# Even layer: order of the pooling tiles, and interleaving of attention heads with the output projection

A Trainium2 kernel in Tile, reviewed for correctness before it was run.

## The reference

~~~python
import math
import jax
import jax.numpy as jnp
from jax import lax
import numpy as np
D_MODEL = 1024
BATCH = 1
SEQ = 512
DEPTH = 2
CHUNK = 64
QBLK = 128
POOL_WINDOWS = (2, 4, 8, 16)
POOL_GROUP = D_MODEL // 8
POOL_WIDTH = POOL_GROUP * len(POOL_WINDOWS)
DSA_HEADS = 8
DSA_HEAD_DIM = D_MODEL // 16
DSA_WIDTH = DSA_HEADS * DSA_HEAD_DIM
KV_RANK = D_MODEL // 8
IDX_HEADS = 4
IDX_DIM = D_MODEL // 16
TOPK_MAX = 256
MIX_WIDTH = POOL_WIDTH + DSA_WIDTH
EVEN_SPLITS = (POOL_WIDTH,
               POOL_WIDTH + DSA_WIDTH,
               POOL_WIDTH + DSA_WIDTH + KV_RANK,
               POOL_WIDTH + DSA_WIDTH + KV_RANK + IDX_HEADS * IDX_DIM,
               POOL_WIDTH + DSA_WIDTH + KV_RANK + IDX_HEADS * IDX_DIM + IDX_DIM)
EVEN_IN = EVEN_SPLITS[-1] + IDX_HEADS
GDN_HEADS = 8
GDN_HEAD_DIM = D_MODEL // GDN_HEADS
GDN_WIDTH = GDN_HEADS * GDN_HEAD_DIM
SHORT_CONV = 4
ODD_SPLITS = (3 * GDN_WIDTH, 4 * GDN_WIDTH, 4 * GDN_WIDTH + GDN_HEADS)
ODD_IN = 4 * GDN_WIDTH + 2 * GDN_HEADS
D_FF = (8 * D_MODEL // 3) // 128 * 128
FFN_CONV = 3
DEEPNORM_ALPHA = (2 * DEPTH) ** 0.25
DEEPNORM_BETA = (8 * DEPTH) ** -0.25
LN_EPS = 1e-5
RMS_EPS = 1e-6
N_EVEN = (DEPTH + 1) // 2
N_ODD = DEPTH // 2
kernel_name = 'hybrid_pool_dsa_gdn_convffn_trunk'
def layer_norm(x, g, b):
    xf = x.astype(jnp.float32)
    mu = xf.mean(-1, keepdims=True)
    var = jnp.square(xf - mu).mean(-1, keepdims=True)
    return ((xf - mu) * lax.rsqrt(var + LN_EPS) * g + b).astype(x.dtype)
def rms_norm(x, g):
    xf = x.astype(jnp.float32)
    return (xf * lax.rsqrt(jnp.mean(xf * xf, -1, keepdims=True) + RMS_EPS) * g).astype(x.dtype)
def l2_norm(x):
    xf = x.astype(jnp.float32)
    return xf * lax.rsqrt(jnp.sum(xf * xf, -1, keepdims=True) + RMS_EPS)
def causal_dwconv(x, w):
    k = w.shape[0]
    return lax.conv_general_dilated(
        x, w[:, None, :], window_strides=(1,), padding=[(k - 1, 0)],
        dimension_numbers=('NWC', 'WIO', 'NWC'), feature_group_count=x.shape[-1])
def adaln_post_norm(x, c, mod_w, mod_b, ln_g, ln_b, sublayer):
    mod = jax.nn.silu(c) @ mod_w + mod_b
    shift, scale, gate = jnp.split(mod[:, None, :], 3, axis=-1)
    y = sublayer(x * (1.0 + scale) + shift)
    return layer_norm(DEEPNORM_ALPHA * x + gate * y, ln_g, ln_b)
def pool_mixer(u, w_pool, scale):
    b, s, _ = u.shape
    ug = u.reshape(b, s, len(POOL_WINDOWS), POOL_GROUP)
    cs = jnp.pad(jnp.cumsum(ug.astype(jnp.float32), axis=1), ((0, 0), (1, 0), (0, 0), (0, 0)))
    t = jnp.arange(1, s + 1)
    means = []
    for gi, win in enumerate(POOL_WINDOWS):
        lo = jnp.maximum(t - win, 0)
        cnt = (t - lo).astype(jnp.float32)
        means.append((cs[:, 1:, gi] - cs[:, lo, gi]) / cnt[None, :, None])
    pooled = jnp.stack(means, axis=2).astype(u.dtype) - ug
    y = jnp.einsum('bsgc,gcd->bsgd', pooled, w_pool)
    return y.reshape(b, s, POOL_WIDTH) * scale
def dsa_attention(q, ckv, q_idx, k_idx, w_idx, w_uk, w_uv):
    b, s, h, dh = q.shape
    topk = min(TOPK_MAX, s // 4)
    nblk = s // QBLK
    q_lat = jnp.einsum('bshd,hrd->bshr', q, w_uk)
    w_idx = w_idx * (IDX_HEADS ** -0.5 * IDX_DIM ** -0.5)
    key_chunk = jnp.arange(s) // CHUNK
    def blocks(t):
        return jnp.moveaxis(t.reshape((b, nblk, QBLK) + t.shape[2:]), 1, 0)
    def attend(args):
        ql, qi, wi, pos = args
        qchunk = pos // CHUNK
        rel = jax.nn.relu(jnp.einsum('bthd,bsd->bths', qi, k_idx).astype(jnp.float32))
        score = jnp.einsum('bths,bth->bts', rel, wi.astype(jnp.float32))
        adm = key_chunk[None, :] <= qchunk[:, None]
        score = jnp.where(adm[None], score, -jnp.inf)
        _, sel = lax.top_k(score, topk)
        kv_sel = jax.vmap(lambda cb, ib: cb[ib])(ckv, sel)
        valid = (sel // CHUNK) <= qchunk[None, :, None]
        logits = jnp.einsum('bthr,btkr->bthk', ql, kv_sel).astype(jnp.float32) * dh ** -0.5
        logits = jnp.where(valid[:, :, None, :], logits, -jnp.inf)
        p = jax.nn.softmax(logits, axis=-1).astype(kv_sel.dtype)
        return jnp.einsum('bthk,btkr->bthr', p, kv_sel)
    qpos = jnp.arange(s).reshape(nblk, QBLK)
    o = lax.map(attend, (blocks(q_lat), blocks(q_idx), blocks(w_idx), qpos))
    o = jnp.moveaxis(o, 0, 1).reshape(b, s, h, KV_RANK)
    return jnp.einsum('bshr,hrd->bshd', o, w_uv)
def pool_dsa_mixer(h, w_in, pool_w, pool_scale, kv_norm, w_uk, w_uv, w_out):
    b, s, _ = h.shape
    proj = h @ w_in
    u, q, ckv, qi, ki, wi = jnp.split(proj, EVEN_SPLITS, axis=-1)
    y_pool = pool_mixer(u, pool_w, pool_scale)
    y_dsa = dsa_attention(q.reshape(b, s, DSA_HEADS, DSA_HEAD_DIM), rms_norm(ckv, kv_norm),
                          qi.reshape(b, s, IDX_HEADS, IDX_DIM), ki, wi, w_uk, w_uv)
    y = jnp.concatenate([y_pool, y_dsa.reshape(b, s, DSA_WIDTH)], axis=-1)
    return y @ w_out
def gated_delta_rule(q, k, v, beta, g):
    b, s, h, dk = q.shape
    dv = v.shape[-1]
    n = s // CHUNK
    def to_chunks(t):
        t = t.astype(jnp.float32).reshape((b, n, CHUNK, h) + t.shape[3:])
        return jnp.moveaxis(t, 3, 1)
    q, k, v, beta, g = [to_chunks(t) for t in (q, k, v, beta, g)]
    q = q * dk ** -0.5
    gc = jnp.cumsum(g, axis=-1)
    ar = jnp.arange(CHUNK)
    strict = ar[:, None] > ar[None, :]
    incl = ar[:, None] >= ar[None, :]
    diff = gc[..., :, None] - gc[..., None, :]
    dec_strict = jnp.where(strict, jnp.exp(jnp.where(strict, diff, 0.0)), 0.0)
    dec_incl = jnp.where(incl, jnp.exp(jnp.where(incl, diff, 0.0)), 0.0)
    kb = k * beta[..., None]
    a = jnp.einsum('bhncd,bhnsd->bhncs', kb, k) * dec_strict
    eye = jnp.eye(CHUNK, dtype=jnp.float32)
    t_mat = lax.linalg.triangular_solve(a + eye, jnp.broadcast_to(eye, a.shape),
                                        left_side=True, lower=True, unit_diagonal=True)
    u = t_mat @ (v * beta[..., None])
    w = t_mat @ (kb * jnp.exp(gc)[..., None])
    attn = jnp.einsum('bhncd,bhnsd->bhncs', q, k) * dec_incl
    q_dec = q * jnp.exp(gc)[..., None]
    k_dec = k * jnp.exp(gc[..., -1:] - gc)[..., None]
    chunk_decay = jnp.exp(gc[..., -1])
    xs = tuple(jnp.moveaxis(t, 2, 0) for t in (q_dec, k_dec, u, w, attn, chunk_decay))
    def step(state, inp):
        qd, kd, uc, wc, at, cd = inp
        v_new = uc - wc @ state
        o = qd @ state + at @ v_new
        state = state * cd[..., None, None] + jnp.swapaxes(kd, -1, -2) @ v_new
        return state, o
    s0 = jnp.zeros((b, h, dk, dv), jnp.float32)
    _, o = lax.scan(step, s0, xs)
    return jnp.transpose(o, (1, 0, 3, 2, 4)).reshape(b, s, h, dv)
def gdn_mixer(h, w_in, conv_w, a_log, dt_bias, out_norm, w_out):
    b, s, _ = h.shape
    proj = h @ w_in
    qkv, gate, beta_raw, a_raw = jnp.split(proj, ODD_SPLITS, axis=-1)
    qkv = jax.nn.silu(causal_dwconv(qkv, conv_w))
    q, k, v = [t.reshape(b, s, GDN_HEADS, GDN_HEAD_DIM) for t in jnp.split(qkv, 3, axis=-1)]
    beta = jax.nn.sigmoid(beta_raw.astype(jnp.float32))
    g = -jnp.exp(a_log.astype(jnp.float32)) * jax.nn.softplus(a_raw.astype(jnp.float32) + dt_bias)
    o = gated_delta_rule(l2_norm(q), l2_norm(k), v, beta, g)
    o = rms_norm(o, out_norm) * jax.nn.silu(gate.reshape(b, s, GDN_HEADS, GDN_HEAD_DIM).astype(jnp.float32))
    return o.reshape(b, s, GDN_WIDTH).astype(h.dtype) @ w_out
def conv_ffn(h, w_up, conv_w, conv_b, w_down):
    up = causal_dwconv(h @ w_up, conv_w) + conv_b
    a, v = jnp.split(up, 2, axis=-1)
    return (jax.nn.silu(a) * v) @ w_down
def setup_inputs(seed: int = 0) -> dict:
    key = jax.random.key(seed)
    keys = iter(jax.random.split(key, 64))
    def nrm(shape, std):
        return std * jax.random.normal(next(keys), shape, jnp.float32)
    d = D_MODEL
    ne, no, nl = N_EVEN, N_ODD, DEPTH
    mod_std = 0.5 * d ** -0.5
    x = nrm((BATCH, SEQ, d), 1.0)
    c = nrm((BATCH, d), 1.0)
    e_mod_w = nrm((ne, d, 3 * d), mod_std)
    e_mod_b = nrm((ne, 3 * d), 0.01)
    e_w_in = nrm((ne, d, EVEN_IN), d ** -0.5)
    e_pool_w = nrm((ne, len(POOL_WINDOWS), POOL_GROUP, POOL_GROUP), POOL_GROUP ** -0.5)
    e_pool_scale = 1.0 + nrm((ne, POOL_WIDTH), 0.1)
    e_kv_norm = 1.0 + nrm((ne, KV_RANK), 0.05)
    e_w_uk = nrm((ne, DSA_HEADS, KV_RANK, DSA_HEAD_DIM), KV_RANK ** -0.5)
    e_w_uv = nrm((ne, DSA_HEADS, KV_RANK, DSA_HEAD_DIM), KV_RANK ** -0.5)
    e_w_out = nrm((ne, MIX_WIDTH, d), DEEPNORM_BETA * MIX_WIDTH ** -0.5)
    e_ln_g = 1.0 + nrm((ne, d), 0.05)
    e_ln_b = nrm((ne, d), 0.01)
    o_mod_w = nrm((no, d, 3 * d), mod_std)
    o_mod_b = nrm((no, 3 * d), 0.01)
    o_w_in = nrm((no, d, ODD_IN), d ** -0.5)
    o_conv_w = nrm((no, SHORT_CONV, 3 * GDN_WIDTH), SHORT_CONV ** -0.5)
    o_a_log = jnp.log(1.0 + 15.0 * jax.random.uniform(next(keys), (no, GDN_HEADS), jnp.float32))
    dt = jnp.exp(jax.random.uniform(next(keys), (no, GDN_HEADS), jnp.float32,
                                    math.log(1e-3), math.log(1e-1)))
    o_dt_bias = dt + jnp.log(-jnp.expm1(-dt))
    o_out_norm = 1.0 + nrm((no, GDN_HEAD_DIM), 0.05)
    o_w_out = nrm((no, GDN_WIDTH, d), DEEPNORM_BETA * GDN_WIDTH ** -0.5)
    o_ln_g = 1.0 + nrm((no, d), 0.05)
    o_ln_b = nrm((no, d), 0.01)
    f_mod_w = nrm((nl, d, 3 * d), mod_std)
    f_mod_b = nrm((nl, 3 * d), 0.01)
    f_w_up = nrm((nl, d, 2 * D_FF), d ** -0.5)
    f_conv_w = nrm((nl, FFN_CONV, 2 * D_FF), FFN_CONV ** -0.5)
    f_conv_b = nrm((nl, 2 * D_FF), 0.01)
    f_w_down = nrm((nl, D_FF, d), DEEPNORM_BETA * D_FF ** -0.5)
    f_ln_g = 1.0 + nrm((nl, d), 0.05)
    f_ln_b = nrm((nl, d), 0.01)
    return {'x': x, 'c': c,
            'e_mod_w': e_mod_w, 'e_mod_b': e_mod_b, 'e_w_in': e_w_in, 'e_pool_w': e_pool_w,
            'e_pool_scale': e_pool_scale, 'e_kv_norm': e_kv_norm, 'e_w_uk': e_w_uk, 'e_w_uv': e_w_uv,
            'e_w_out': e_w_out, 'e_ln_g': e_ln_g, 'e_ln_b': e_ln_b,
            'o_mod_w': o_mod_w, 'o_mod_b': o_mod_b, 'o_w_in': o_w_in, 'o_conv_w': o_conv_w,
            'o_a_log': o_a_log, 'o_dt_bias': o_dt_bias, 'o_out_norm': o_out_norm, 'o_w_out': o_w_out,
            'o_ln_g': o_ln_g, 'o_ln_b': o_ln_b,
            'f_mod_w': f_mod_w, 'f_mod_b': f_mod_b, 'f_w_up': f_w_up, 'f_conv_w': f_conv_w,
            'f_conv_b': f_conv_b, 'f_w_down': f_w_down, 'f_ln_g': f_ln_g, 'f_ln_b': f_ln_b}
def reference(x, c, e_mod_w, e_mod_b, e_w_in, e_pool_w, e_pool_scale, e_kv_norm, e_w_uk, e_w_uv,
              e_w_out, e_ln_g, e_ln_b, o_mod_w, o_mod_b, o_w_in, o_conv_w, o_a_log, o_dt_bias,
              o_out_norm, o_w_out, o_ln_g, o_ln_b, f_mod_w, f_mod_b, f_w_up, f_conv_w, f_conv_b,
              f_w_down, f_ln_g, f_ln_b):
    for layer in range(DEPTH):
        i = layer // 2
        if layer % 2 == 0:
            mixer = lambda h: pool_dsa_mixer(h, e_w_in[i], e_pool_w[i], e_pool_scale[i], e_kv_norm[i],
                                             e_w_uk[i], e_w_uv[i], e_w_out[i])
            x = adaln_post_norm(x, c, e_mod_w[i], e_mod_b[i], e_ln_g[i], e_ln_b[i], mixer)
        else:
            mixer = lambda h: gdn_mixer(h, o_w_in[i], o_conv_w[i], o_a_log[i], o_dt_bias[i],
                                        o_out_norm[i], o_w_out[i])
            x = adaln_post_norm(x, c, o_mod_w[i], o_mod_b[i], o_ln_g[i], o_ln_b[i], mixer)
        ffn = lambda h: conv_ffn(h, f_w_up[layer], f_conv_w[layer], f_conv_b[layer], f_w_down[layer])
        x = adaln_post_norm(x, c, f_mod_w[layer], f_mod_b[layer], f_ln_g[layer], f_ln_b[layer], ffn)
    return x
_drawn_inputs = setup_inputs
def setup_inputs(seed=0):
    import zlib
    import numpy as np
    out = dict(_drawn_inputs(seed))
    spreads = {}
    factors = {'e_mod_b': 8.0,
     'e_pool_scale': 7.636,
     'e_kv_norm': 8.0,
     'e_w_uk': 5.031,
     'e_ln_b': 5.7,
     'o_mod_b': 8.0,
     'o_a_log': 8.0,
     'o_dt_bias': 2.685,
     'o_out_norm': 8.0,
     'o_ln_b': 5.658,
     'f_mod_b': 8.0,
     'f_conv_b': 8.0,
     'f_ln_b': 3.76}
    for name, (base, spread) in spreads.items():
        noise = np.random.default_rng([zlib.crc32(name.encode()), seed]).standard_normal(out[name].shape)
        drawn = base * np.exp(spread * noise) if base else spread * noise
        out[name] = jnp.asarray(drawn.astype(out[name].dtype))
    for name, factor in factors.items():
        out[name] = (out[name] * factor).astype(out[name].dtype)
    return out
~~~

## The kernel before

This version passed the check below.

Parts that the change does not touch are left out, as marked.

~~~python
import math
from contextlib import ExitStack
import concourse.bass as bass
import concourse.tile as tile
from concourse import bass_utils, mybir
from concourse.masks import make_identity, make_lower_triangular, make_upper_triangular
from concourse._compat import with_exitstack
F32 = mybir.dt.float32
F32R = mybir.dt.float32r
AF = mybir.ActivationFunctionType
ALU = mybir.AluOpType
P = 128
S = 512
D = 1024
NB = S // P
KC = D // P
DFF = 2688
NF = DFF // P
ALPHA = 4.0 ** 0.25
LN_EPS = 1e-5
RMS_EPS = 1e-6
class Trunk:
    def __init__(self, ctx, tc, a, out, subs):
        self.tc, self.nc, self.a, self.out, self.subs = tc, tc.nc, a, out, subs
        pool = lambda name, **k: ctx.enter_context(tc.tile_pool(name=name, **k))
        self.const = pool("const", bufs=1)
        self.sm = pool("small", bufs=2)
        self.big = pool("big", bufs=1)
        self.psum = pool("psum", bufs=5, space=bass.MemoryType.PSUM)
        self.dram = pool("scratch", bufs=1, space=bass.MemoryType.DRAM)
        self.uid = 0
        self.started = None
        self.hold = None
        self.gens = []
        self.parts = {}
        self.turns = {}
        self.made = None
        self.ahead = None
        self.gate_d = self.dram.tile([1, D], F32, name="gate_d")
    def nm(self, s):
        self.uid += 1
        return f"{s}_{self.uid}"
    def after(self, inst, prev):
        self.tc.add_manual_dep(inst.ins, prev.ins.name, mybir.DependencyInfo(mybir.DependencyClass.NoSync, mybir.DependencyReason.DATA), reason="order")
    def behind(self, inst, prev):
        self.tc.add_manual_dep(inst.ins, prev.ins.name, mybir.DependencyInfo(mybir.DependencyClass.Sync, mybir.DependencyReason.DATA), reason="order")
    def go(self, gen, rate=1):
        item = [gen, rate]
        self.gens.append(item)
        return item
    def pump(self, n=1):
        for _ in range(n):
            for item in list(self.gens):
                for _ in range(item[1]):
                    if next(item[0], self) is self:
                        self.gens.remove(item)
                        break
    def drain(self):
        while self.gens:
            self.pump()
    BUFS = {"wr": 3, "wh": 5, "wl": 5, "h4": 8, "g4": 14, "t": 5, "c": 5, "x": 4, "xn": 2, "gate": 1, "mr": 2, "acc": 1}
    def b(self, tag, shape, dt=F32):
        return self.big.tile(shape, dt, tag=tag, name=self.nm(tag), bufs=self.BUFS[tag])
    def s(self, shape, tag, dt=F32, bufs=2):
        return self.sm.tile(shape, dt, tag=tag, name=self.nm(tag), bufs=bufs)
    def ps(self, tag="chain"):
        return self.psum.tile([P, 512], F32, tag=tag, name=self.nm(tag), bufs={"main": 4, "chain": 3, "side": 1}[tag])
    def split(self, src, shape, htag, ltag, lo_eng=None):
        nc = self.nc
        hi, lo = self.b(htag, shape, F32R), self.b(ltag, shape, F32R)
        nc.scalar.activation(hi, src, AF.Copy)
        (lo_eng or nc.vector).tensor_tensor(lo, src, hi.bitcast(F32), op=ALU.subtract)
        return hi, lo
    def mm3(self, ps, l, r, start, stop):
        mm = self.nc.tensor.matmul
        inst = mm(ps, l[0], r[0], start=start, stop=False)
        mm(ps, l[0], r[1], start=False, stop=False)
        mm(ps, l[1], r[0], start=False, stop=stop)
        return inst
    def raw_w(self, src, c0, n=P):
        raw = self.b("wr", [P, KC, n])
        self.nc.sync.dma_start(raw, src[:, c0:c0 + n].rearrange("(k p) n -> p k n", p=P))
        return raw
    def load_w(self, src, c0, n=P, lo_eng=None, tags=("wh", "wl")):
        return self.split(self.raw_w(src, c0, n), [P, KC, n], *tags, lo_eng)
    def load_rows(self, src, r0, tags=("wh", "wl"), lo_eng=None):
        raw = self.b("wr", [P, D])
        self.nc.sync.dma_start(raw, src[r0:r0 + P, :])
        return self.split(raw, [P, D], *tags, lo_eng)
    FIRST = 5
    ORDER = [(t[0], int(t[1])) for t in ("g0 g1 g2 g3 g4 k0 k1 k2 k3 k4 k5 k6 k7 q0 q1 q2 q3 g5 "
                                         "q4 q5 q6 q7 v0 v1 v2 v3 v4 v5 v6 v7 g6 g7").split()]
    QUIET = [("q", 4), ("q", 5), ("q", 6), ("q", 7)]
    YS = [("v", 0), ("v", 2), ("v", 4), ("v", 6)]
    def tiles(self, kind):
        if kind == "f":
            return [(n * P, P) for f in range(NF) for n in (f, NF + f)]
        if kind == "o":
            col = {"g": 3 * D, "k": D, "q": 0, "v": 2 * D}
            return [(4 * D, 16)] + [(col[k] + n * P, P) for k, n in self.ORDER]
        return [(1152, P), (1280, P), (1408, 68), (1024, P)] + [(512 + j * P, P) for j in range(4)] + [(j * P, P) for j in (3, 2, 1, 0)]
    def prefetch(self, i, lo_eng=None):
        self.pre = []
        if i < len(self.subs):
            kind, l = self.subs[i]
            src = self.a[{"e": "e_w_in", "o": "o_w_in", "f": "f_w_up"}[kind]][l]
            self.pre = [self.load_w(src, *t, lo_eng) for t in self.tiles(kind)[:self.FIRST]]
    TURN = {0: 2, 2: 3}
    def proj(self, ps, w, h, cols=slice(0, S), ks=range(KC)):
        for k in ks:
            inst = self.mm3(ps[:, cols], [t[:, k, :] for t in w], [t[k // 2][:, k % 2, cols] for t in h], k == 0, k == KC - 1)
        return inst
    def projs(self, src, tiles, h, start=None, lo_eng=None):
        nc = self.nc
        first = self.FIRST if start is None else 4
        ws, pss = [], []
        if start is None:
            ws = self.pre
            pss = [self.ps("main" if n < 4 else "side") for n in range(first)]
            for n, (t, w, p) in enumerate(zip(tiles, ws, pss)):
                inst = self.proj(p[:t[1]], w, h, slice(0, S // 2))
                if n in self.TURN:
                    self.after(self.turns[self.TURN[n]], inst)
            self.turns = {}
        else:
            done = [0] * first
            made = 0
            next(start)
            for b, nk in enumerate(self.BLOCKS):
                made += nk
                for t in tiles[len(ws):min(first, len(ws) + 2)]:
                    ws.append(self.load_w(src, *t, nc.gpsimd))
                    pss.append(self.ps("main" if len(pss) < 4 else "side"))
                todo = list(enumerate(zip(tiles, ws, pss)))
                late = b == len(self.BLOCKS) - 2
                if late:
                    next(start)
                for n, (t, w, p) in todo:
                    self.proj(p[:t[1]], w, h, ks=range(done[n], made))
                    done[n] = made
                if not late and b + 1 < len(self.BLOCKS):
                    next(start)
        AHEAD, ROOM = 2, int(self.kind == "o")
        eng = lambda n: lo_eng[n] if isinstance(lo_eng, list) else lo_eng
        ahead = [self.load_w(src, *t, eng(first + n)) for n, t in enumerate(tiles[first:first + AHEAD])]
        raws = [self.raw_w(src, *t) for t in tiles[first + AHEAD:first + AHEAD + ROOM]]
        for t, w, p in zip(tiles, ws, pss):
            if start is None:
                self.proj(p[:t[1]], w, h, slice(S // 2, S))
            yield p[:t[1]]
        for n in range(first, len(tiles)):
            m = tiles[n][1]
            p = self.ps("main")
            self.proj(p[:m], ahead.pop(0), h)
            if n + AHEAD + ROOM < len(tiles):
                raws.append(self.raw_w(src, *tiles[n + AHEAD + ROOM]))
            if raws:
                raw = raws.pop(0)
                ahead.append(self.split(raw, list(raw.shape), "wh", "wl", eng(n + AHEAD)))
            yield p[:m]
    def load_x(self, tb, t, c):
        self.nc.sync.dma_start(t, self.a["x"][0, tb * P:(tb + 1) * P, c])
        return t
    def columns(self, parts, name):
        nc = self.nc
        st = self.s([P, P], "stage")
        inst = nc.gpsimd.memset(st, 0.0)
        if self.started is not None:
            self.after(inst, self.started)
        r = 0
        for ap, n in parts:
            nc.sync.dma_start(st[r:r + n, :], ap)
            r += n
        p = self.ps()
        nc.tensor.transpose(p[:, :P], st, self.ident)
        o = self.const.tile([P, r], F32, name=name)
        nc.vector.tensor_copy(o[:, :r], p[:, :r])
        return o
    def setup(self):
        nc, a, c = self.nc, self.a, self.const
        self.xs = [self.b("x", [P, D]) for _ in range(NB)]
        self.ident = c.tile([P, P], F32, name="ident")
        make_identity(nc, self.ident)
        self.junk = c.tile([P, P], F32, name="junk")
        nc.vector.memset(self.junk, 1.0)
        self.ones = c.tile([P, P], F32R, name="ones")
        nc.vector.tensor_copy(self.ones, self.junk)
        self.mhalf = c.tile([P, 32], F32, name="mhalf")
        nc.vector.memset(self.mhalf, -0.5)
        self.cs = self.columns([(a["c"][0].rearrange("(k p) -> k p", p=P), KC)], "cs")
        nc.scalar.activation(self.cs[:, :KC], self.cs[:, :KC], AF.Silu)
        kind, l = self.subs[0]
        self.pc0 = self.columns([(a[kind + "_mod_b"][l, 0:2 * D].rearrange("(r p) -> r p", p=P), 16)], "pc0")
        nc.vector.tensor_scalar(self.pc0[:, KC:], self.pc0[:, KC:], 1.0, None, op0=ALU.add)
    def params(self):
        a = self.a
        parts = []
        for i, (kind, l) in enumerate(self.subs):
            parts.append((a[kind + "_mod_b"][l, 0:2 * D].rearrange("(r p) -> r p", p=P), 16))
            parts.append((a[kind + "_ln_g"][l].rearrange("(r p) -> r p", p=P), 8))
            parts.append((a[kind + "_ln_b"][l].rearrange("(r p) -> r p", p=P), 8))
        self.pc = self.columns(parts, "pc")
    def mod_acc(self, i, j, tag=None, into="acc"):
        nc = self.nc
        kind, l = self.subs[i]
        w = self.a[kind + "_mod_w"][l]
        kind = self.kind
        tag = tag or ("g4" if kind == "f" else "mr")
        if into == "acc":
            acc = self.b("acc", [P, D])
            parts = [acc[:, q * 512:(q + 1) * 512] for q in range(2)]
        else:
            parts = [self.b(into, [P, 512]) for _ in range(2)]
        for k in range(KC):
            c = self.cs[:, k:k + 1]
            whole = tag == "g4"
            for q, part in enumerate([acc] if whole else parts):
                n = D if whole else 512
                raw = self.b(tag, [P, n])
                nc.sync.dma_start(raw, w[k * P:(k + 1) * P, j * D + q * n:j * D + (q + 1) * n])
                if kind == "e":
# ... lines 222 to 250 left out
    def mod_gb(self, i, sums=(None, None)):
# ... lines 252 to 254 left out
        G = self.s([P, KC], "G")
        nc.vector.tensor_scalar(G, sc, 1.0, None, op0=ALU.add)
        B = sh
        if i > 0:
            c0 = 32 * (i - 1) + 16
            B = self.s([P, KC], "B")
# ... lines 261 to 264 left out
    def mod_gate(self, i, keep=False):
# ... lines 266 to 272 left out
        g = None if keep else self.b("gate", [P, D])
        for q, part in enumerate(parts):
            hi, lo = self.b("mr", [P, 512], F32R), self.b("mr", [P, 512], F32R)
            nc.scalar.activation(hi, part, AF.Copy)
# ... lines 277 to 314 left out
    def make_h(self, tb, xn, h):
        nc = self.nc
        G, B = self.GB
# ... lines 318 to 335 left out
    BLOCKS = (2, 2, 1, 1, 1, 1)
    def start(self, h):
# ... lines 338 to 340 left out
        k0 = 0
        for b, nk in enumerate(self.BLOCKS):
            n = nk * P
            cs = slice(k0 * P, k0 * P + n)
            for tb, x in enumerate(self.xs):
                nc.sync.dma_start(x[:, cs], self.a["x"][0, tb * P:(tb + 1) * P, cs])
            accs = {}
# ... lines 348 to 432 left out
    def affine(self, i):
        if i > 0:
            self.load_ln(i - 1, "gate", "acc")
            for n, x in enumerate(self.xs):
                inst = self.nc.gpsimd.tensor_tensor(x, x, self.lng, op=ALU.mult)
                if n == 0:
# ... lines 439 to 442 left out
    def ffn(self, i, l, h):
# ... lines 444 to 446 left out
        gs = [self.b("g4", [P, 2, S]) for _ in range((NF + 1) // 2)]
        side = self.go(self.side(i), 2)
        av = []
        tiles = self.tiles("f")
        for (c0, _), p in zip(tiles, self.projs(a["f_w_up"][l], tiles, h, self.begin)):
# ... lines 452 to 458 left out
            if len(av) == 2:
# ... lines 460 to 463 left out
                if self.before_o(i):
                    side[1] = 2 + f % 2
                self.pump()
        self.drain()
        hn = self.new_h() if i + 1 < len(self.subs) else None
        pss = [[self.ps(("chain", "side", "main")[max(0, 2 * tb + q - 2) if 2 * tb + q < 4 else 2]) for q in range(2)] for tb in range(NB)]
        LAST = 5
# ... lines 471 to 474 left out
        if self.before_o(i) and i + 2 < len(self.subs):
            self.go(self.sums(i + 2))
        for j in range(len(gs)):
            n = min(2, NF - 2 * j)
            tag = ("wh", "wl") if j == 0 else ("h4", "h4") if j < len(gs) - 3 else ("g4", "g4")
            g = self.split(gs[j][:, :n, :], [P, n, S], *tag)
            for f in range(2 * j, 2 * j + n):
                w = self.load_rows(a["f_w_down"][l], f * P, ("wh", "wl") if f <= NF - LAST else ("g4", "g4"))
                if f < NF - LAST:
                    for tb in range(NB):
                        for q in range(2):
                            mms(tb, q, f, w, g)
                    self.pump()
                else:
                    late.append((f, w, g))
# ... lines 490 to 501 left out
    def run(self):
        self.setup()
        h = self.new_h()
        for i, (kind, l) in enumerate(self.subs):
            self.begin = self.start(h) if i == 0 else None
            self.kind = kind
# ... lines 508 to 510 left out
    def out_proj(self, i, wsrc, lhs):
# ... lines 512 to 534 left out
        for tb in (2, 3):
            pss[tb] = [self.ps("main") for _ in range(2)]
            for q in range(2):
                for n, f in enumerate(order):
                    inst = mms(tb, q, f, f == order[0], f == order[-1])
                    if (tb, q, n) in ((2, 1, 4), (3, 0, 6)):
# ... lines 541 to 576 left out
    def even(self, i, l, h):
        nc, a = self.nc, self.a
        mm, tr = nc.tensor.matmul, nc.tensor.transpose
        NEG = -1e30
        PAD = 16
# ... lines 582 to 613 left out
        def scores():
# ... lines 615 to 618 left out
            for tb in range(1, NB):
# ... lines 620 to 630 left out
                    else:
                        nc.vector.scalar_tensor_tensor(acc, r[:, :n], s, acc, op0=ALU.mult, op1=ALU.add)
                nc.vector.memset(acc[:64, n - 64:n], NEG)
                if tb == 1:
                    self.go(topk())
                yield
        ck = self.b("g4", [P, 2, S])
        ckn, cknT = ck[:, 0, :].rearrange("p (j r) -> p j r", r=P), ck[:, 1, :]
        ct = self.b("t", [P, S])
        nc.scalar.activation(ct, next(out), AF.Copy)
        def latent():
            p = self.ps()
            ss = self.s([P, NB], "ss")
            for tb in range(NB):
                c = slice(tb * P, (tb + 1) * P)
                tr(p[:, c], ct[:, c], self.ident)
            for tb in range(NB):
                c = slice(tb * P, (tb + 1) * P)
                nc.scalar.activation(self.junk, p[:, c], AF.Square, accum_out=ss[:, tb:tb + 1])
            nc.vector.tensor_scalar(ss, ss, 1.0 / P, RMS_EPS, op0=ALU.mult, op1=ALU.add)
            nc.gpsimd.tensor_tensor(ss, ss, self.mhalf[:, :NB], op=ALU.pow)
            for tb in range(NB):
                nc.vector.scalar_tensor_tensor(ckn[:, tb, :], p[:, tb * P:(tb + 1) * P], ss[:, tb:tb + 1], kvn, op0=ALU.mult, op1=ALU.mult)
            yield
            p = self.ps()
            for tb in range(NB):
                tr(p[:, tb * P:(tb + 1) * P], ckn[:, tb, :], self.ident)
            nc.scalar.activation(cknT, p, AF.Copy)
        qT = [self.b("g4", [P, 2, S]) for _ in range(2)]
        wv = self.b("g4", [P, 8, 64])
        wp = self.b("xn", [P, 4, P])
        nc.sync.dma_start(wp, a["e_pool_w"][l].rearrange("g c d -> c g d"))
        wk = self.b("xn", [P, 8, 64])
        nc.sync.dma_start(wk, a["e_w_uk"][l].rearrange("h r d -> r h d"))
        nc.sync.dma_start(wv, a["e_w_uv"][l].rearrange("h r d -> r h d"))
        def keys():
            for j in range(4):
                p = self.ps()
                mm(p, wk[:, 2 * j:2 * j + 2, :], cknT, start=True, stop=True)
                nc.scalar.activation(kT[j // 2][:, j % 2, :], p, AF.Copy)
                yield
            for tb in range(NB):
                p = self.ps()
                mm(p, cknT[:, tb * P:(tb + 1) * P], wv, start=True, stop=True)
                nc.scalar.activation(vs[tb // 2][:, tb % 2, :], p, AF.Copy)
                yield
        self.go(scores())
        self.go(latent())
        self.go(self.side(i), 2)
        kT, vs = ([self.b("x", [P, 2, S]) for _ in range(2)] for _ in range(2))
        for j in range(4):
            if j == 1:
                self.go(keys(), 2)
            nc.scalar.activation(qT[j // 2][:, j % 2, :], next(out), AF.Copy)
            self.pump()
        yh = [self.b("g4", [P, 2, S], F32R) for _ in range(4)]
        yl = [self.b("g4", [P, 2, S], F32R) for _ in range(4)]
        TT = ("main", "chain", "chain", "chain")
        LT = ("main", "main", "chain", "chain")
        def attend(tb, j, gap):
            n = (tb + 1) * P
            cols = slice(tb * P, n)
            both = 2 * n <= S
            lgs = self.b("h4", [P, 2, n])
            ps = [self.ps(LT[tb])[:, :n] for _ in range(2)]
            for e in range(2):
                r = slice(64 * e, 64 * e + 64)
                mm(ps[e], qT[j // 2][r, j % 2, cols], kT[j // 2][r, j % 2, :n], start=True, stop=True)
            for e in range(2):
                lg = lgs[:, e, :]
                mx = self.s([P, 2], "mx", bufs=12)
                nc.vector.tensor_tensor_reduce(lg, ps[e], mb[tb], -0.125, 3e38, op0=ALU.add, op1=ALU.min, accum_out=mx[:, 0:1])
                nc.scalar.activation(lg, lg, AF.Exp, bias=mx[:, 0:1], scale=-1.0, accum_out=mx[:, 1:2])
                nc.vector.reciprocal(mx[:, 1:2], mx[:, 1:2])
                nc.gpsimd.tensor_scalar(lg, lg, mx[:, 1:2], 1.0, op0=ALU.mult, op1=ALU.mult)
            for _ in range(gap):
                yield
            pT = self.b("h4", [P, tb + 1, 2, P])
            ps = [self.ps(TT[tb]) for _ in range(1 if both else 2)]
            for e in range(2):
                for c in range(tb + 1):
                    c0 = c * P + (e * n if both else 0)
                    tr(ps[0 if both else e][:, c0:c0 + P], lgs[:, e, c * P:(c + 1) * P], self.ident)
            if both:
                nc.scalar.activation(pT, ps[0][:, :2 * n].rearrange("p (e c t) -> p c e t", e=2, t=P), AF.Copy)
            else:
                for e in range(2):
                    nc.scalar.activation(pT[:, :, e, :], ps[e][:, :n].rearrange("p (c t) -> p c t", t=P), AF.Copy)
            yield
            p = self.ps()[:, :P]
            for e in range(2):
                hd = 2 * j + e
                for c in range(tb + 1):
                    mm(p[64 * e:64 * e + 64, :], vs[c // 2][:, c % 2, hd * 64:(hd + 1) * 64], pT[:, c, e, :], start=c == 0, stop=c == tb)
            hi, lo = yh[2 + j // 2][:, j % 2, cols], yl[2 + j // 2][:, j % 2, cols]
            nc.scalar.activation(hi, p, AF.Copy)
            nc.vector.tensor_tensor(lo, p, hi.bitcast(F32), op=ALU.subtract)
        def pooled(gi, p):
            u = self.b("g4", [P, PAD + S])
            nc.gpsimd.memset(u[:, :PAD], 0.0)
            nc.scalar.activation(u[:, PAD:], p, AF.Copy)
            src = u
            for st in range(gi + 1):
                lag = 1 << st
                dst = self.b("g4", [P, PAD + S])
                nc.gpsimd.memset(dst[:, :lag], 0.0)
                nc.gpsimd.tensor_tensor(dst[:, lag:], src[:, lag:], src[:, :PAD + S - lag], op=ALU.add)
                src = dst
            w = 2 << gi
            m = self.b("t", [P, S])
            nc.vector.scalar_tensor_tensor(m, src[:, PAD:], 1.0 / w, u[:, PAD:], op0=ALU.mult, op1=ALU.subtract)
            nc.vector.tensor_tensor(m[:, :w - 1], src[:, PAD:PAD + w - 1], inv[:, :w - 1], op=ALU.mult)
            nc.vector.tensor_tensor(m[:, :w - 1], m[:, :w - 1], u[:, PAD:PAD + w - 1], op=ALU.subtract)
            for _ in range(3):
                yield
            p = self.ps()
            mm(p, wp[:, gi, :], m, start=True, stop=True)
            hi, lo = yh[gi // 2][:, gi % 2, :], yl[gi // 2][:, gi % 2, :]
            nc.scalar.activation(hi, p, AF.Copy, scale=psc[:, gi:gi + 1])
            nc.vector.scalar_tensor_tensor(lo, p, psc[:, gi:gi + 1], hi.bitcast(F32), op0=ALU.mult, op1=ALU.subtract)
        for j, gi in enumerate((3, 2, 1, 0)):
            self.go(pooled(gi, next(out)))
            self.pump()
            if j > 0:
                self.go(attend(0, j - 1, 2))
        self.go(attend(0, 3, 2))
        for j in range(4):
            self.go(attend(1, j, 2))
            self.pump()
        first = self.out_proj2(i, a["e_w_out"][l], lambda tb, f: [t[f // 2][:, f % 2, tb * P:(tb + 1) * P] for t in (yh, yl)],
                               lambda tb: self.load_x(tb, self.b("t", [P, 512]), slice(0, 512)))
        for n in range(8):
            self.go(attend(2 + n // 4, n % 4, 2))
            self.pump()
            for _ in range(2):
                next(first)
        for n in range(4):
            self.pump()
            for _ in range(2):
                next(first)
        self.drain()
        self.xs = [self.b("x", [P, D]) for _ in range(NB)]
        for tb, x in enumerate(self.xs):
            c = slice(512, D)
            self.load_x(tb, x[:, c], c)
        for _ in first:
            pass
        return self.hn
    def odd(self, i, l, h):
        nc, a = self.nc, self.a
        win = a["o_w_in"][l]
        H = 8
        mm, tr = nc.tensor.matmul, nc.tensor.transpose
        def k1(name, n=P):
            return self.s([P, n], name, bufs=1)
        def bc(ap, n):
            return ap.unsqueeze(2).to_broadcast([P, ap.shape[1], n])
        def over(ap, m):
            return ap.unsqueeze(1).to_broadcast([P, m, ap.shape[1]])
        up, low = k1("up"), k1("low")
        make_upper_triangular(nc, up, 1.0)
        make_lower_triangular(nc, low, 1.0, diag=False)
        cw = self.columns([(a["o_conv_w"][l].rearrange("k (n p) -> (k n) p", p=P), 96), (a["o_out_norm"][l:l + 1, :], 1)], "ocw")
        dtb, alg = k1("dtb", H), k1("alg", H)
        nc.sync.dma_start(dtb, a["o_dt_bias"][l:l + 1, :].partition_broadcast(P))
        nc.sync.dma_start(alg, a["o_a_log"][l:l + 1, :].partition_broadcast(P))
        NH = NB * H
        z, e = k1("z", 64), k1("e", 64)
        beta, t1, t2, t3, g, gc = (k1(n, NH) for n in ("beta", "t1", "t2", "t3", "g", "gc"))
        ex = k1("ex", 3 * NH)
        eg, er, el = ex[:, :NH], ex[:, NH:2 * NH], ex[:, 2 * NH:]
        ssk, ssq = k1("ssk", NH), k1("ssq", NH)
        rk, c2, br2, rb, fq = (k1(n, NH) for n in ("rk", "c2", "br2", "rb", "fq"))
        hcol = lambda t, hd: t.rearrange("p (t h) -> p t h", h=H)[:, :, hd]
        th = lambda t: t.rearrange("p (t h) -> p t h", h=H)
        v4 = lambda p: p.rearrange("p (t s) -> p t s", s=P)
        pc = lambda t, n: t[:, n * P:(n + 1) * P]
        dram = lambda name, shape: self.dram.tile(shape, F32, name=name)
        a_d, x_d, xt_d = dram("a_d", [H, NB, P, P]), dram("x_d", [NB, NH, 32, 32]), dram("xt_d", [NB, NH, 32, 32])
        vb_d, kd_d, at_d = (dram(n, [NB, P, D]) for n in ("vb_d", "kd_d", "at_d"))
        og_d = dram("og_d", [H, P, S])
        put = lambda d, hd, t: nc.sync.dma_start(d[:, :, hd * P:(hd + 1) * P].rearrange("t p d -> p t d"), t)
        def gate(hd, p):
            gt = self.b("t", [P, S])
            inst = nc.scalar.activation(gt, p, AF.Silu)
            if self.exp is not None:
                self.after(inst, self.exp)
            nc.sync.dma_start(og_d[hd], gt)
            return inst
        def scalars(ba, silu):
            p = self.ps()
            for tb in range(NB):
                tr(p[:, 16 * tb:16 * tb + 16], ba[:, tb * P:(tb + 1) * P], self.ident[:16, :16])
            p4 = p[:, :64].rearrange("p (t x h) -> p t x h", x=2, h=H)
            z4 = z.rearrange("p (x t h) -> p t x h", x=2, h=H)
            nc.vector.tensor_copy(z4[:, :, 0, :], p4[:, :, 0, :])
            nc.vector.tensor_tensor(z4[:, :, 1, :], p4[:, :, 1, :], over(dtb, NB), op=ALU.add)
            bz, az, be, ae = z[:, :NH], z[:, NH:], e[:, :NH], e[:, NH:]
            nc.vector.scalar_tensor_tensor(e, z, -1.0, z, op0=ALU.mult, op1=ALU.min)
            inst = nc.scalar.activation(e, e, AF.Exp)
            self.after(inst, silu)
            self.exp = nc.scalar.activation(alg, alg, AF.Exp)
            self.after(self.exp, inst)
            nc.vector.tensor_scalar(t1, ae, 2.0, None, op0=ALU.add)
            nc.vector.reciprocal(t1, t1)
            nc.vector.tensor_tensor(t1, t1, ae, op=ALU.mult)
            nc.vector.tensor_tensor(t2, t1, t1, op=ALU.mult)
            nc.vector.tensor_scalar(t3, t2, 1.0 / 17, None, op0=ALU.mult)
            for n in (15, 13, 11, 9, 7, 5, 3):
                nc.vector.scalar_tensor_tensor(t3, t3, 1.0 / n, t2, op0=ALU.add, op1=ALU.mult)
            nc.vector.scalar_tensor_tensor(t3, t3, 1.0, t1, op0=ALU.add, op1=ALU.mult)
            nc.vector.tensor_scalar(az, az, 0.0, None, op0=ALU.max)
            nc.vector.scalar_tensor_tensor(t3, t3, 2.0, az, op0=ALU.mult, op1=ALU.add)
            nc.vector.scalar_tensor_tensor(th(g), th(t3), -1.0, over(alg, NB), op0=ALU.mult, op1=ALU.mult)
            yield
            p = self.ps()
            for tb in range(NB):
                mm(pc(p, tb)[:H], g[:, tb * H:(tb + 1) * H], up, start=True, stop=True)
            for t in self.rows:
                t.append(self.b("c", [H, S], F32R))
            rh, rl = (t[0] for t in self.rows)
            nc.scalar.activation(rh, p[:H], AF.Copy)
            nc.vector.tensor_tensor(rl, p[:H], rh.bitcast(F32), op=ALU.subtract)
            p = self.ps()
            for n, m in enumerate((up, low, self.ones.bitcast(F32))):
                mm(p[:, NH * n:NH * n + NH], m, g, start=True, stop=True)
            nc.vector.tensor_copy(gc, p[:, :NH])
            inst = nc.scalar.activation(ex, p[:, :3 * NH], AF.Exp)
            self.after(inst, silus[-1])
            self.exp = inst
            nc.vector.tensor_scalar(t1, bz, 0.0, None, op0=ALU.is_ge)
            nc.vector.tensor_tensor(beta, t1, be, op=ALU.max)
            nc.vector.tensor_scalar(t1, be, 1.0, None, op0=ALU.add)
            nc.vector.reciprocal(t1, t1)
            nc.vector.tensor_tensor(beta, beta, t1, op=ALU.mult)
        def decays(heads):
            for hd in heads:
                p = self.ps()
                for n, r in enumerate(self.rows):
                    mm(p, sel[:, hd, :], r[0], start=n == 0, stop=n == 1)
                nc.vector.tensor_tensor(v4(p), v4(p), bc(hcol(gc, hd), P), op=ALU.subtract)
                nc.scalar.activation(p, p, AF.Abs)
                inst = nc.scalar.activation(dec(hd), v4(p), AF.Exp, scale=-1.0)
                self.after(inst, self.exp)
                self.exp = inst
        def conv(c0, p, out=None):
            n = c0 // P
            t = self.b("t", [P, S])
            nc.scalar.activation(t, p, AF.Identity, scale=cw[:, 72 + n:73 + n])
            for k in (1, 2, 3):
                nc.vector.scalar_tensor_tensor(t[:, k:], p[:, :S - k], cw[:, 24 * (3 - k) + n:24 * (3 - k) + n + 1], t[:, k:], op0=ALU.mult, op1=ALU.add)
            late.append(lambda: nc.scalar.activation(t if out is None else out, t, AF.Silu))
            return t
        def silu():
            for fn in late:
# ... lines 886 to 1018 left out
        E = mybir.EngineType
        with self.tc.manual_schedule(engines={E.PE, E.Activation, E.DVE}):
# ... lines 1021 to 1023 left out
            for kind, hd in self.ORDER:
                p = next(out)
                if kind == "g":
# ... lines 1027 to 1030 left out
                    elif hd == 4:
                        for _ in todo:
                            pass
                        self.go(self.side(i))
                elif kind == "k":
                    conv(D + hd * P, p, kh(hd))
                    if hd < 3:
                        decays(range(3 * hd, min(H, 3 * hd + 3)))
                    self.go(k_chain(hd))
                elif kind == "q":
                    if hd % 2 == 0:
                        qT += pairs(1)
                    conv(hd * P, p, qh(hd))
                    self.go(q_chain(hd))
                    if hd == 3:
                        self.go(invert())
                    if hd == 7:
                        nc.vector.scalar_tensor_tensor(c2, br2, -1.0, eg, op0=ALU.mult, op1=ALU.mult)
                else:
                    self.go(v_chain(hd, conv(2 * D + hd * P, p)))
                    if hd == 3:
                        nc.vector.tensor_scalar(fq, fq, P ** -0.5, None, op0=ALU.mult)
                if (kind, hd) in self.YS:
                    self.go(y_chain(self.YS.index((kind, hd))))
                self.pump()
                if (kind, hd) not in self.ORDER[5:7]:
                    silu()
# ... lines 1058 to 1066 left out
        def step(tb, grp, vb, kd, at):
# ... lines 1068 to 1074 left out
            if tb > 0:
                p = ps()
                for n, hd in enumerate(hs):
                    mm(pc(p, n), kh(hd)[:, cs], st[:, n, :], start=True, stop=True)
                for n, hd in enumerate(hs):
                    nc.vector.scalar_tensor_tensor(R[:, n, :], pc(p, n), col(c2, hd), R[:, n, :], op0=ALU.mult, op1=ALU.add)
                p = ps()
                o = self.b("c", [P, 4, P])
                for n, hd in enumerate(hs):
                    mm(pc(p, n), qh(hd)[:, cs], st[:, n, :], start=True, stop=True)
                for n, hd in enumerate(hs):
                    nc.scalar.activation(o[:, n, :], pc(p, n), AF.Copy, scale=col(eg, hd))
                yield
            p = ps()
            for n, hd in enumerate(hs):
                mm(pc(p, n), Y(hd)[:, tb, :], R[:, n, :], start=True, stop=True)
            vp = self.b("c", [P, 4, P])
            nc.scalar.activation(vp, v4(p), AF.Copy)
            yield
            if tb < NB - 1:
                p = ps()
                for n, hd in enumerate(hs):
                    mm(pc(p, n), kd[:, hd, :], vp[:, n, :], start=True, stop=True)
                for n, hd in enumerate(hs):
                    if tb > 0:
                        nc.vector.scalar_tensor_tensor(st[:, n, :], st[:, n, :], col(el, hd), pc(p, n), op0=ALU.mult, op1=ALU.add)
                if tb == 0:
                    nc.vector.tensor_copy(st, v4(p))
            p = ps()
            for n, hd in enumerate(hs):
                mm(pc(p, n), at[:, hd, :], vp[:, n, :], start=True, stop=True)
            if tb > 0:
# ... lines 1107 to 1136 left out
        nxt = ld(0)
        steps = KC
        for tb in range(NB):
            vb, kd, at, og = nxt
# ... lines 1141 to 1143 left out
            for _ in range(3 if tb else 2):
                for gen in gens:
                    next(gen)
                    self.pump()
                    if 1 in ys and steps > 3:
                        steps -= 1
                        next(first)
            self.go(out_norm(tb, vb, og))
        for _ in range(steps):
            next(first)
            self.pump()
        self.drain()
        for _ in first:
            pass
        return self.hn
_INS = ["x", "c", "e_mod_w", "e_mod_b", "e_w_in", "e_pool_w", "e_pool_scale", "e_kv_norm", "e_w_uk", "e_w_uv", "e_w_out",
# ... lines 1160 to 1164 left out
def kernel(**inputs):
# ... lines 1166 to 1170 left out
    for name in _INS:
        arr = _np.ascontiguousarray(inputs[name])
        arrays[f"in_{name}_dram"] = arr
        aps[name] = nc.dram_tensor(f"in_{name}_dram", arr.shape, mybir.dt.from_np(arr.dtype), kind="ExternalInput").ap()
    out = nc.dram_tensor("out_0_dram", (1, S, D), F32, kind="ExternalOutput").ap()
# ... lines 1176 to 1180 left out
~~~

## The change

The change lets the even layer's output projection start earlier. The pooling groups are projected and mixed in the order 1, 0, 3, 2, so the first contraction rows of `yh`/`yl` are ready sooner. The attention heads of token block 0 are launched one per pooling tile. The heads of blocks 1 to 3 then share one twelve-trip loop, in which `out_proj2` advances slowly at first and faster later, so the tensor engine has projection work while the softmax chains run.

~~~diff
--- before.py
+++ after.py
@@ -97,9 +97,9 @@
             return [(n * P, P) for f in range(NF) for n in (f, NF + f)]
         if kind == "o":
             col = {"g": 3 * D, "k": D, "q": 0, "v": 2 * D}
             return [(4 * D, 16)] + [(col[k] + n * P, P) for k, n in self.ORDER]
-        return [(1152, P), (1280, P), (1408, 68), (1024, P)] + [(512 + j * P, P) for j in range(4)] + [(j * P, P) for j in (3, 2, 1, 0)]
+        return [(1152, P), (1280, P), (1408, 68), (1024, P)] + [(512 + j * P, P) for j in range(4)] + [(j * P, P) for j in (1, 0, 3, 2)]
     def prefetch(self, i, lo_eng=None):
         self.pre = []
         if i < len(self.subs):
             kind, l = self.subs[i]
@@ -747,23 +747,18 @@
             mm(p, wp[:, gi, :], m, start=True, stop=True)
             hi, lo = yh[gi // 2][:, gi % 2, :], yl[gi // 2][:, gi % 2, :]
             nc.scalar.activation(hi, p, AF.Copy, scale=psc[:, gi:gi + 1])
             nc.vector.scalar_tensor_tensor(lo, p, psc[:, gi:gi + 1], hi.bitcast(F32), op0=ALU.mult, op1=ALU.subtract)
-        for j, gi in enumerate((3, 2, 1, 0)):
+        for j, gi in enumerate((1, 0, 3, 2)):
             self.go(pooled(gi, next(out)))
             self.pump()
-            if j > 0:
-                self.go(attend(0, j - 1, 2))
-        self.go(attend(0, 3, 2))
-        for j in range(4):
-            self.go(attend(1, j, 2))
-            self.pump()
+            self.go(attend(0, j, 2))
         first = self.out_proj2(i, a["e_w_out"][l], lambda tb, f: [t[f // 2][:, f % 2, tb * P:(tb + 1) * P] for t in (yh, yl)],
                                lambda tb: self.load_x(tb, self.b("t", [P, 512]), slice(0, 512)))
-        for n in range(8):
-            self.go(attend(2 + n // 4, n % 4, 2))
+        for n, steps in enumerate((0, 1, 1, 1, 1, 1, 1, 2, 2, 2, 2, 2)):
+            self.go(attend(1 + n // 4, n % 4, 2))
             self.pump()
-            for _ in range(2):
+            for _ in range(steps):
                 next(first)
         for n in range(4):
             self.pump()
             for _ in range(2):
~~~

## The check

The check is the build for the chip, then a run in the instruction-level simulator with its race detector on. The run must end, and the outputs must be finite and agree with the reference within bounds. The ways it can end:

A. it passes
B. a data race: two accesses to the same memory (SBUF, PSUM or DRAM) that nothing orders, a PSUM bank conflict among them
C. a semaphore race: a wait that different increments can meet, or an increment or clear that is not ordered with a wait and can change what the wait sees
D. deadlock or hang: instructions wait on each other for ever, whether the build finds the cycle, the simulator stops, or the run times out
E. NaN or inf turns up in an output or on the way
F. wrong values: finite, but they differ from the reference by more than the check allows
G. a read of memory that was never written or still holds another tile's data, or an access out of bounds
H. the build refuses the kernel: no space, an operand or instruction that the hardware rules do not allow, or a check of the builder such as low-precision accumulation
I. the chip stops the program with an error

## The review, before the run

**Tile order.** `tiles("e")` now ends `(1, 0, 3, 2)` and the loop enumerates the same tuple. Each `next(out)` therefore feeds the right `gi`, `wp[:, gi, :]`, `psc` and `yh[gi // 2]`. Safe.

**Counts.** Pumps after the pooling loop were 4+8+4 and are now 12+4, so both versions make 16. Projection steps before the last loop were 8×2=16, and the new tuple also sums to 16. The generators for scores, topk and keys keep their distance from blocks 1 to 3.

**Read before write of `yh`/`yl`.** `attend(.., 2)` finishes on its fourth `next`, and so does `pooled`.
- Groups 1, 0, 3, 2 finish at pumps 4, 5, 6, 7.
- Block 0 heads finish at pumps 5 to 8, and block 1 heads at pumps 8 to 11.
- Steps 1 to 6 come after pumps 6 to 11, and steps 7 and 8 after pump 12.

In ascending row order every operand is already written in code order. The body of `out_proj2` is not shown, but the step counts fit.

**`kT`, `vs`, `mb[0]` for the earlier block 0 heads.** `keys()` runs at rate 2 from the second query tile, so `kT` is complete before pooling starts and `vs` at pump 1. `mb[0]` needs no top-k, since `scores` starts at block 1. It is probably set up front, though that code is not shown.

**PSUM tag `main` against SBUF tag `h4`.** This place deserves the least trust.
- `main` has 4 slots and `chain` and `side` have 3+1. These are all 8 banks that the Trainium skill's PSUM page gives per partition, so none is spare.
- `h4` has 8 slots. `proj` reads `t[k // 2][:, k % 2, cols] for t in h`, which is four hi and four lo tiles of `[P, 2, S]`. They fit no other tag: `ffn` already holds eleven `g4` tiles of 14 beside `h`. So `h` fills `h4` until the last projection tile has read it.
- `attend` takes `lgs = self.b("h4", [P, 2, n])`. Its two logit banks come from `LT[0] = "main"`. The only reader that frees them is `tensor_tensor_reduce(lg, ps[e], ...)`, which writes `lgs`. A block 0 head started before the last projection thus pins two `main` banks until that projection has run.

Before the change, `if j > 0` delayed the heads. The `main` order was P3, P2, P1, A00a, A00b, P0, A01a and so on. Only one head (two banks) preceded the last projection P0, which found a bank, finished and released `h`.

Now `self.go(attend(0, j, 2))` follows every pump:
- j=0: P1, pump 1, launch head 0.
- j=1: P0, pump 2 runs head 0, taking A00a and A00b. Launch head 1.
- j=2: P3, pump 3 runs head 1, taking A01a and A01b. P3's bank is freed by the copy into `u`.
- j=3: `next(out)` wants a `main` bank for P2.

The first-write order is A00a, A00b, P3, A01a, A01b, P2. Tiles of one tag keep that order, so P2 cannot go ahead of A01b. All four `main` slots then hold logits of heads 0 and 1. Their reductions wait for an `h4` slot, all eight `h4` slots wait for P2's reads of `h`, and P2 waits for a `main` slot. The cycle is closed, and reordering other ready work cannot break it. The build should find it.

**`out_proj2` on `main`.** Heads (1,2) and (1,3) and the transposes of (0,3) now fall after step 1. This blocks only if the projection holds all four banks that early. Loading only half of `x` suggests that it holds one or two.

**Races and numerics.** The ordering edges come from the framework. The arithmetic of each head and group is unchanged.

Chances: A 6, B 1, C 1, D 87, E 0, F 1, G 2, H 2, I 0.

Forecast: D.

## The result

The version deadlocked.

~~~text
DeadlockException: Deadlock detected!
Tile stage_1008_5202 (needed by I-5203, InstMemset from kernel.py::167) is waiting for a slot of tag 'stage' of pool 'small' (bufs=2); all of that tag's slots are held by stage_556_2385, stage_558_2392.
Tile x_490_2032 (needed by I-2036, InstDMACopy from kernel.py::162) is waiting for a slot of tag 'x' of pool 'big' (bufs=4); all of that tag's slots are held by x_119_551, x_120_552, x_121_553, x_122_554.
Tile h4_272_1138 (needed by I-1144, InstCustomDveAnt from kernel.py::702) is waiting for a slot of tag 'h4' of pool 'big' (bufs=8); all of that tag's slots are held by h4_10_102, h4_11_103, h4_12_104, h4_13_105, h4_14_106, h4_15_107, h4_16_108, h4_9_101.
Tile gate_584_2605 (needed by I-2607, InstDMACopy from kernel.py::432) is waiting for a slot of tag 'gate' of pool 'big' (bufs=1); all of that tag's slots are held by gate_228_973.
Tile main_304_1262 (needed by I-1263, InstMatmult from kernel.py::76) is waiting for a slot of tag 'main' of pool 'psum' (bufs=4); all of that tag's slots are held by main_273_1139, main_274_1140, main_294_1229, main_295_1230.
Tile wh_506_2081 (needed by I-2083, InstActivation from kernel.py::71) is waiting for a slot of tag 'wh' of pool 'big' (bufs=5); all of that tag's slots are held by wh_258_1093, wh_352_1440, wh_355_1446, wh_374_1511, wh_402_1618.
Tile wr_514_2097 (needed by I-2098, InstDMACopy from kernel.py::550) is waiting for a slot of tag 'wr' of pool 'big' (bufs=3); all of that tag's slots are held by wr_505_2079, wr_508_2085, wr_511_2091.
If the tiles on a line above must be live at the same time, raise bufs= for their tag or give some of them another tag.
  line 1171, in kernel: with tile.TileContext(nc, schedule_with_timeline_sim=True) as tc:
~~~

## The repair

A later version passed the same check. Against the failing version:

~~~diff
--- before.py
+++ after.py
@@ -685,33 +685,33 @@
             self.pump()
         yh = [self.b("g4", [P, 2, S], F32R) for _ in range(4)]
         yl = [self.b("g4", [P, 2, S], F32R) for _ in range(4)]
         TT = ("main", "chain", "chain", "chain")
         LT = ("main", "main", "chain", "chain")
         def attend(tb, j, gap):
             n = (tb + 1) * P
             cols = slice(tb * P, n)
             both = 2 * n <= S
-            lgs = self.b("h4", [P, 2, n])
+            lgs = self.b("h4" if tb else "c", [P, 2, n])
             ps = [self.ps(LT[tb])[:, :n] for _ in range(2)]
             for e in range(2):
                 r = slice(64 * e, 64 * e + 64)
                 mm(ps[e], qT[j // 2][r, j % 2, cols], kT[j // 2][r, j % 2, :n], start=True, stop=True)
             for e in range(2):
                 lg = lgs[:, e, :]
                 mx = self.s([P, 2], "mx", bufs=12)
                 nc.vector.tensor_tensor_reduce(lg, ps[e], mb[tb], -0.125, 3e38, op0=ALU.add, op1=ALU.min, accum_out=mx[:, 0:1])
                 nc.scalar.activation(lg, lg, AF.Exp, bias=mx[:, 0:1], scale=-1.0, accum_out=mx[:, 1:2])
                 nc.vector.reciprocal(mx[:, 1:2], mx[:, 1:2])
                 nc.gpsimd.tensor_scalar(lg, lg, mx[:, 1:2], 1.0, op0=ALU.mult, op1=ALU.mult)
             for _ in range(gap):
                 yield
-            pT = self.b("h4", [P, tb + 1, 2, P])
+            pT = self.b("h4" if tb else "c", [P, tb + 1, 2, P])
             ps = [self.ps(TT[tb]) for _ in range(1 if both else 2)]
             for e in range(2):
                 for c in range(tb + 1):
                     c0 = c * P + (e * n if both else 0)
                     tr(ps[0 if both else e][:, c0:c0 + P], lgs[:, e, c * P:(c + 1) * P], self.ident)
             if both:
                 nc.scalar.activation(pT, ps[0][:, :2 * n].rearrange("p (e c t) -> p c e t", e=2, t=P), AF.Copy)
             else:
                 for e in range(2):
~~~

## Which parts matter

Each of these was run through the same check:

- only the part of the repair at lines 694 to 694 (from `lgs = self.b("h4", [P, 2, n])`) of the failing version: passed the check
- only the part of the repair at lines 708 to 708 (from `pT = self.b("h4", [P, tb + 1, 2, P])`) of the failing version: deadlocked, as before

## Why

The fault lies in one added line together with one that was already there. The added line is the unconditional `self.go(attend(0, j, 2))` in the pooling loop. The older line is `lgs = self.b("h4", [P, 2, n])`.

The tag `h4` has eight slots, and the message shows all of them held by `h4_9` to `h4_16`. Before `run` calls `h = self.new_h()`, `setup` numbers eight names: four `x` tiles, and a stage tile and a chain bank for each of two `columns` calls. The next eight numbers are 9 to 16, so these holders are `h`. `proj` reads every tile of `h`, so they are released only after the last projection tile.

Trips of the pooling loop, in code order:
- Trip 2 (j=1): the pump runs head 0. It names `h4_272`, then `main_273` and `main_274`, its two logit banks (`LT[0]` is "main").
- Trip 3 (j=2): a projection tile takes a `main` bank, which the copy into `u` frees. The pump then runs head 1, whose banks are `main_294` and `main_295`. Two `mx` tiles take 296 and 297. `pooled(3)` then names `u`, four `dst` tiles and `m`, which are 298 to 303.
- Trip 4 (j=3): the next name is `main_304`, the last projection tile, group 2. Its waiter is the matmul at line 76, the first one in `mm3`.

The `h4` holders therefore come before `h4_272` in code order, but their last reader, the projection into `main_304`, comes after it. The four `main` holders come before `main_304`. `main_273` and `main_274` are freed by head 0's `tensor_tensor_reduce` (line 702, where I-1144 sits), which must first write `h4_272`. Head 1's pair waits the same way for its own `lgs`, though the message lists only one waiter per tag.

The cycle is this: `main_304` waits for a logit bank, the reductions wait for an `h4` slot, and `h` waits for the projection into `main_304`. Tiles of one tag are first written in code order, so the projection cannot go ahead of head 1.

The earlier version started its first head at the end of trip 2, so only that head ran before the last projection. Its two banks left room for the projection, and `h` could then be released.

The `x` line fits as a consequence. Its four holders match the four `kT` and `vs` tiles, which the stuck heads still have to read. The waiters on `stage`, `gate`, `wh` and `wr` are taken as later victims. Their code is partly left out, and they were not counted.

The cure is the change of the `lgs` line to `"h4" if tb else "c"`. With only that line the version passed. The block 0 reductions now write a slot of a tag that `h` does not fill, so the logit banks drain and the last projection gets one. This breaks the cycle and does not merely quiet the check.

The same change to `pT` is not needed. Alone it deadlocked as before. A block 0 `pT` first appears in the pump of trip 4, after that trip's `next(out)` has named `main_304`, so it is behind `main_304` in code order. What moving it gains is not shown.

The new tile order `(1, 0, 3, 2)` and the `steps` tuple stay in the passing version, so they need no repair. Restoring the one-trip delay of the heads should also break the cycle, but that was not run. Nor do the runs show how much room is left in `c`.

## On a chip

The slot cycle stops the build, at the `TileContext` line in the message, so no program from this version reaches a chip. This rests on the tool message. It is a real resource cycle in the order the code asks for, not a rule that only a checker imposes.

## The review in hindsight

The forecast was right, and so was the mechanism. The deciding step was listing the first writes of `main` as "A00a, A00b, P3, A01a, A01b, P2" and asking what frees the logit banks. That led to `tensor_tensor_reduce`, which needs an `h4` tile while `h` fills all eight slots until P2 has read it. The comparison with the earlier order, where one head preceded the last projection, explained why the older version passed.

The tool's holders agree: eight tiles of `h`, and the logit pairs of heads 0 and 1. The claim that `h` sits in `h4` was reached by excluding other tags; the numbering in `setup` and the message now confirm it. The side doubt about `out_proj2` did not come true, since the repaired version keeps its step counts and passes. There is no real flaw to name.

## What to carry to other kernels

When a change starts work earlier, list the first writes of each shared tag in the new code order and count the slots held when the next older-stage tile asks for one. For every holder, find the reader that frees it and the tile that reader must write first. If all slots of the shared tag are held and each holder's output tag is full of tiles which the waiting stage itself still has to read, the cycle is closed. Giving the early output a tag that the older stage does not occupy can break it, as the single `lgs` line did here.
